# A change to a kernel

A Trainium2 kernel in Tile for eight cores. Each change is traced through the code before it is run; then its result is given, and at the end why.

## The inputs

From the reference program:

~~~python
D_MODEL = 2048
BATCH = 1
SEQ = 256
DEPTH = 1
CHUNK = 64
N_MEM = 256
MIX_WIDTH = D_MODEL
CONV_CH = MIX_WIDTH // 2
CONV_WIDTH = 31
SGU_CH = MIX_WIDTH - CONV_CH
SGU_GROUPS = 8
SGU_GROUP_DIM = SGU_CH // SGU_GROUPS
GMLP_CHUNK = 128
XA_HEADS = 4
XA_HEAD_DIM = D_MODEL // XA_HEADS
D_FF = 5632
MACARON_SCALE = 0.5
RMS_EPS = 1e-6
LN_EPS = 1e-5
kernel_name = "hybrid_conformer_conv_gmlp_macaron"
_drawn_inputs = setup_float32
def setup_float32(seed: int = 0) -> dict:
    key = jax.random.key(0)
    ks = jax.random.split(key, 32)
    L, D, F = DEPTH, D_MODEL, D_FF
    def nrm(k, shape, fan_in):
        return jax.random.normal(k, shape, jnp.float32) * (fan_in ** -0.5)
    def gain(k, shape):
        return 1.0 + 0.05 * jax.random.normal(k, shape, jnp.float32)
    def bias(k, shape, s=0.02):
        return s * jax.random.normal(k, shape, jnp.float32)
    return {
        "x": jax.random.normal(ks[0], (BATCH, SEQ, D), jnp.float32),
        "mem": jax.random.normal(ks[1], (BATCH, N_MEM, D), jnp.float32),
        "ffn1_norm": gain(ks[2], (L, D)),
        "ffn1_w_in": nrm(ks[3], (L, D, 2 * F), D),
        "ffn1_w_out": nrm(ks[4], (L, F, D), F),
        "mix_norm": gain(ks[5], (L, D)),
        "w_mix_in": nrm(ks[6], (L, D, 2 * CONV_CH + 2 * SGU_CH), D),
        "conv_w": nrm(ks[7], (L, CONV_WIDTH, CONV_CH), CONV_WIDTH),
        "conv_b": bias(ks[8], (L, CONV_CH)),
        "conv_ln_g": gain(ks[9], (L, CONV_CH)),
        "conv_ln_b": bias(ks[10], (L, CONV_CH)),
        "sgu_ln_g": gain(ks[11], (L, SGU_CH)),
        "sgu_ln_b": bias(ks[12], (L, SGU_CH)),
        "sgu_w": nrm(ks[13], (L, SGU_GROUPS, GMLP_CHUNK, GMLP_CHUNK), GMLP_CHUNK),
        "sgu_b": 1.0 + 0.1 * jax.random.normal(ks[14], (L, SGU_GROUPS, GMLP_CHUNK), jnp.float32),
        "out_norm_conv": gain(ks[15], (L, CONV_CH)),
        "out_norm_sgu": gain(ks[16], (L, SGU_CH)),
        "w_mix_out": nrm(ks[17], (L, MIX_WIDTH, D), MIX_WIDTH),
        "xattn_norm": gain(ks[18], (L, D)),
        "mem_norm": gain(ks[19], (L, D)),
        "w_q": nrm(ks[20], (L, D, D), D),
        "w_kv": nrm(ks[21], (L, D, 2 * D), D),
        "w_o": nrm(ks[22], (L, D, D), D),
        "ffn2_norm": gain(ks[23], (L, D)),
        "ffn2_w_in": nrm(ks[24], (L, D, 2 * F), D),
        "ffn2_w_out": nrm(ks[25], (L, F, D), F),
        "final_norm": gain(ks[26], (D,)),
    }
def setup_float32(seed=0):
    import zlib
    import numpy as np
    out = dict(_drawn_inputs(seed))
    spreads = {}
    factors = {'conv_b': 2.772,
     'conv_ln_b': 5.714,
     'sgu_ln_g': 3.541,
     'sgu_ln_b': 8.0,
     'xattn_norm': 8.0,
     'mem_norm': 8.0,
     'ffn2_norm': 3.941}
    for name, (base, spread) in spreads.items():
        noise = np.random.default_rng([zlib.crc32(name.encode()), seed]).standard_normal(out[name].shape)
        drawn = base * np.exp(spread * noise) if base else spread * noise
        out[name] = __import__('jax').numpy.asarray(drawn.astype(out[name].dtype))
    for name, factor in factors.items():
        out[name] = (out[name] * factor).astype(out[name].dtype)
    return out
def setup_inputs():
    return {k: jnp.asarray(v).astype(jnp.bfloat16) for k, v in setup_float32(0).items()}
~~~

## The kernel

This version passes the check below. Parts that the changes do not touch are left out, as marked.

~~~python
from contextlib import ExitStack, contextmanager
import concourse.bass as bass
import concourse.tile as tile
from concourse import mybir
from concourse.masks import make_identity
BF = mybir.dt.bfloat16
H = mybir.dt.float16
F32 = mybir.dt.float32
I32 = mybir.dt.int32
ALU = mybir.AluOpType
ACTF = mybir.ActivationFunctionType
AX = mybir.AxisListType
GROUPS = [list(range(8))]
ALL8 = ("core_a", "core_b", "hbm")
D = 2048
KT = 16
FPC = 704
RMS_EPS = 1e-6
LN_EPS = 1e-5
CUTS = [(0, 160), (160, 96)]
def input_shard_spec():
    v = (None, ALL8)
    return {
        "ffn1_w_out": (None, ALL8, None),
        "ffn2_w_out": (None, ALL8, None),
        "mix_norm": v,
        "xattn_norm": v,
        "ffn2_norm": v,
        "final_norm": (ALL8,),
        "conv_w": (None, None, ALL8),
        "conv_b": v,
        "conv_ln_g": v,
        "conv_ln_b": v,
        "sgu_ln_g": v,
        "sgu_ln_b": v,
        "sgu_w": (None, ALL8, None, None),
        "sgu_b": (None, ALL8, None),
        "out_norm_conv": v,
        "out_norm_sgu": v,
        "w_mix_out": (None, None, ALL8),
        "w_q": (None, None, ("core_a", "core_b")),
        "w_o": (None, None, ALL8),
    }
BEHIND = {
    "rs1_0": 6,
    "e2_0": 9.5,
    "e3_0": 5,
    "rs1_1": 4.5,
    "e4_0": 0,
    "e2_1": 1.5,
    "ek": 3,
    "e5_0": 0,
    "e3_1": 3,
    "e4_1": 3,
    "ev0": 0,
    "ev1": 3,
    "e6_0": 0,
    "e5_1": 6,
    "e7_0": 3.5,
    "e6_1": 4.5,
    "e7_1": 40,
}
class Plan:
    def __init__(self, dma):
        self.dma, self.on, self.gate, self.pe_end, self.end = dma, False, 0.0, 0.0, 0.0
        self.free = {"PE": 0.0, "ACT": 0.0, "DVE": 1.0, "Pool": 0.0}
        self.avail, self.arr = {}, {}
    def op(self, eng, name, args, kw):
        if not self.on:
            return
        aps = [a for a in list(args) + list(kw.values()) if hasattr(a, "shape") and hasattr(a, "name")]
        if not aps:
            return
        out = kw.get("out", aps[0])
        ins = [a for a in aps if a is not out]
        outs = [out] + [kw[k] for k in ("accum_out",) if k in kw]
        n = 1
        for d in out.shape[1:]:
            n *= d
        if eng == "PE":
            n = ins[-1].shape[-1] if name == "transpose" else n
            d = n * (0.0021 if ins[-1].dtype == F32 else 0.00052)
        elif eng == "ACT":
            d = 0.1 + n * 0.00083 + (0.09 if len(outs) > 1 else 0.0)
        elif eng == "DVE":
            if name in ("tensor_reduce", "reduce_max"):
                n = 1
                for e in ins[0].shape[1:]:
                    n *= e
            d = 0.07 + n * (0.0006 if out.dtype == H and n > 300 else 0.001)
        else:
            d = 0.55
        t = self.free[eng]
        for a in ins:
            t = max(t, self.avail.get(a.name, 0.0) + 0.13)
        t += d
        self.free[eng] = t
        for o in outs:
            self.avail[o.name] = t if eng != "PE" else t + 0.07
        if eng == "PE":
            self.pe_end = t
        self.end = max(self.end, t)
    def load(self, nm, dur):
        self.dma = max(self.dma, self.gate) + dur
        self.arr[nm] = self.dma + 1.8
    def send(self, nm, dur, src, dst):
        t = max(self.free["Pool"], self.avail.get(src.name, 0.0) + 0.1)
        self.free["Pool"] = t + 0.1
        self.gate = t + 1.0
        self.dma = max(self.dma, t + 0.5) + dur
        self.arr[nm] = self.avail[dst.name] = self.dma + 0.9
    def run(self, threads):
        live = []
        for prio, g in threads:
            wait, pe, tmin = next(g)
            live.append([tmin, prio, pe, g, None])
        now = 0.0
        while live:
            for x in live:
                if x[4] and all(n in self.arr for n in x[4]):
                    x[0], x[4] = max([x[0], now] + [self.arr[n] for n in x[4]]), None
            cand = [
                (max(x[0], self.free["PE"] if x[2] > 0.25 else 0.0), x[1], i) for i, x in enumerate(live) if not x[4]
            ]
            best = None
            for key, prio, i in sorted(cand):
                pe = live[i][2]
                if any(p < prio and live[j][2] > 0 and k < key + pe - 0.5 for k, p, j in cand if j != i):
                    continue
                best = i
                break
            if not cand:
                raise RuntimeError("the plan waits for " + repr([x[4] for x in live]))
            if best is None:
                best = min(cand)[2]
            x = live[best]
            self.end = self.pe_end = max(x[0], 0.0)
            try:
                wait, pe, tmin, *prio = next(x[3])
                now = max(now, x[0])
                x[0], x[2] = self.end if wait > 0.25 else self.pe_end, pe
                if isinstance(tmin, tuple):
                    x[4] = tmin
                else:
                    x[0] = max(x[0], tmin)
                if prio:
                    x[1] = prio[0]
            except StopIteration:
                live.pop(best)
class Eng:
    def __init__(self, eng, name, plan):
        self.eng, self.name, self.plan = eng, name, plan
    def __getattr__(self, attr):
        f = getattr(self.eng, attr)
        def call(*args, **kw):
            self.plan.op(self.name, attr, args, kw)
            return f(*args, **kw)
        return call
def kernel(tc, ins, outs):
    nc = tc.nc
    V, A, G, T, S = nc.vector, nc.scalar, nc.gpsimd, nc.tensor, nc.sync
    ET = mybir.EngineType
    pid_s = S.partition_id()
    pid_v = V.partition_id()
    M = Plan(11.7)
    V, A, G, T = Eng(V, "DVE", M), Eng(A, "ACT", M), Eng(G, "Pool", M), Eng(T, "PE", M)
    with ExitStack() as es:
        es.enter_context(nc.allow_non_contiguous_dma(reason="small vectors"))
        const = es.enter_context(tc.tile_pool(name="const", bufs=1))
        wpool = es.enter_context(tc.tile_pool(name="wpool", bufs=1))
        act = es.enter_context(tc.tile_pool(name="act", bufs=1))
        work = es.enter_context(tc.tile_pool(name="work", bufs=2))
        psA = es.enter_context(tc.tile_pool(name="psA", bufs=5, space=bass.MemoryType.PSUM))
        psB = es.enter_context(tc.tile_pool(name="psB", bufs=3, space=bass.MemoryType.PSUM))
        loads = []
        depth = [3]
        queue = []
        gate = [None]
        def after(i, on, why):
            tc.add_manual_dep(
                i.ins, on.ins.name, mybir.DependencyInfo(mybir.DependencyClass.Sync, mybir.DependencyReason.DATA), reason=why
            )
        def load(out, in_, nm=None):
            i = S.dma_start(out=out, in_=in_)
            if M.on:
                n = 1
                for d in in_.shape:
                    n *= d
                M.load(nm, n * 2 / 330e3 * (2 if in_.shape[-1] < 256 else 1))
            if gate[0] is not None:
                after(i, gate[0], "behind a send")
            elif len(loads) >= depth[0]:
                after(i, loads[-depth[0]], "pace loads")
            loads.append(i)
            return i
        vec1 = const.tile([16, 128], BF, name="vec1")
        S.dma_start(out=vec1[:], in_=ins["ffn1_norm"][0, :].rearrange("(k p) -> k p", p=128))
        xn_t = act.tile([128, 2, D], BF, name="xn", tag="natA")
        xn = [xn_t[:, 0, :], xn_t[:, 1, :]]
        load(xn[0], ins["x"][0, 0:128, :])
        idf = const.tile([128, 128], F32, name="idf")
        make_identity(nc, idf[:])
        idb = const.tile([128, 128], BF, name="idb")
        V.tensor_copy(out=idb[:], in_=idf[:])
        idh = const.tile([128, 128], H, name="idh")
        V.tensor_copy(out=idh[:], in_=idf[:])
        idq = const.tile([128, 128], H, name="idq")
        V.tensor_scalar(idq[:], idf[:], 0.25, None, ALU.mult)
        onesf = const.tile([128, 128], F32, name="onesf")
        V.memset(onesf[:], 1.0)
        onesb = const.tile([128, 128], BF, name="onesb")
        V.memset(onesb[:], 1.0)
        mhalf = const.tile([128, 2], F32, name="mhalf")
        V.memset(mhalf[:], -0.5)
        zero = const.tile([128, 1], F32, name="zero")
        V.memset(zero[:], 0.0)
        oD = const.tile([128, 2], BF, name="oD")
        V.memset(oD[:, 0:1], 1.0 / D)
        V.memset(oD[:, 1:2], 1.0 / 1024)
        vecs = const.tile([64, 128], BF, name="vecs")
        V.memset(vecs[:], 0.0)
        apad = const.tile([128, 30 + 256], H, name="apad")
        V.memset(apad[:, 0:30], 0.0)
        sel = const.tile([128, 64], F32, name="sel")
        V.tensor_scalar(sel[:], idf[:, bass.ds((pid_v % 2) * 64, 64)], 512.0, None, ALU.mult)
        gap = const.tile([1, 1], F32, name="gap")
        dummy = const.tile([128, 1], F32, name="dummy")
        SEG = [(0, 0, 256), (1, 0, 320), (0, 256, 448), (1, 320, 384)]
        OFF = [0, 256, 576, 1024]
        F0 = (0, 128, 320, 448, 576, 256)
        last_out = const.tile([128, D], BF, name="last_out")
        G.memset(last_out[64:128, :], 0.0)
        def ffn_loads(pre, w_in, w_out):
            wv = w_in[0].rearrange("(k p) f -> p k f", p=128)
            win, wout, todo = {}, {}, []
            def one_in(gu, c0, cn, off, kc):
                if kc not in win:
                    win[kc] = wpool.tile([128, 8, 1408], BF, name=f"{pre}win{kc}", tag=f"win{kc}")
                load(
                    win[kc][:, :, off : off + cn],
                    wv[:, kc * 8 : kc * 8 + 8, bass.ds(pid_s * FPC + (gu * 5632 + c0), cn)],
                    f"{pre}in{off}",
                )
            def one_out(k):
                kp = 128 if k < 5 else 64
                t = last_out if k == 5 else wpool.tile([128, D], BF, name=f"{pre}wout{k}", tag=f"wout{k}")
                load(t[:kp, :], w_out[0, F0[k] : F0[k] + kp, :], f"{pre}out{k}")
                wout[k] = t
            for (gu, c0, cn), off in zip(SEG, OFF):
                for kc in range(2):
                    todo.append(lambda gu=gu, c0=c0, cn=cn, off=off, kc=kc: one_in(gu, c0, cn, off, kc))
            for k in range(6):
                todo.append(lambda k=k: one_out(k))
            return win, wout, todo
        win1, wout1, todo = ffn_loads("f1", ins["ffn1_w_in"], ins["ffn1_w_out"])
        todo[0]()
        todo[1]()
        load(xn[1], ins["x"][0, 128:256, :])
        for f in todo[2:]:
            f()
        xs_own = []
        for h in range(2):
            t = const.tile([128, 256], BF, name=f"xso{h}")
            S.dma_start(out=t[:], in_=ins["x"][0, h * 128 : (h + 1) * 128, bass.ds(pid_s * 256, 256)])
            xs_own.append(t)
        wmi = wpool.tile([128, KT, 4, 128], BF, name="wmi")
        wmiv = ins["w_mix_in"][0].rearrange("(k p) f -> p k f", p=128)
        def q_mi(b, c):
            load(wmi[:, c * 8 : c * 8 + 8, b, :], wmiv[:, c * 8 : c * 8 + 8, bass.ds(pid_s * 128 + b * 1024, 128)], f"wmi{b}")
        wkvv = ins["w_kv"][0].rearrange("(k p) f -> p k f", p=128)
        def get(nm, shape, tag, dt=BF):
            if nm not in w:
                w[nm] = wpool.tile(shape, dt, name=nm, tag=tag)
            return w[nm]
        def q_16(nm, tag, v, c):
            load(get(nm, [128, KT, 256], tag)[:, c * 8 : c * 8 + 8, :], v[:, c * 8 : c * 8 + 8, :], nm)
        wmov = ins["w_mix_out"][0].rearrange("(k p) f -> p k f", p=128)
        def q_q(c):
            wqv = ins["w_q"][0].rearrange("(k p) f -> p k f", p=128)
            load(get(f"wq{c}", [128, 4, 512], f"wout{c}")[:], wqv[:, c * 4 : c * 4 + 4, :], "wq")
        wov = ins["w_o"][0].rearrange("(k p) f -> p k f", p=128)
        w = {}
        def two(fn, *a, need=None):
            for c in range(2):
                queue.append((need, lambda c=c: fn(*a, c)))
        def q_mem(h):
            load(memn[:, h, :], ins["mem"][0, h * 128 : (h + 1) * 128, :], f"mem{h}")
        memn = act.tile([128, 2, D], BF, name="memn", tag="natA")
        for c in range(2):
            q_mi(1, c)
        q_mem(0)
        depth[0] = 2
        flags = set()
        two(q_mi, 0)
        queue.append((None, lambda: q_mem(1)))
        two(q_mi, 3)
        two(q_mi, 2)
        two(q_16, "wk", "wk0", wkvv[:, :, bass.ds(pid_s * 256, 256)])
        two(q_16, "wmo", "wk1", wmov)
        two(q_16, "wv", "win0", wkvv[:, :, bass.ds(pid_s * 256 + 2048, 256)], need="inB")
        for c in range(4):
            queue.append(("outB", lambda c=c: q_q(c)))
        two(q_16, "wo", "wk0", wov, need="K")
        vT = const.tile([128, 64], F32, name="vT")
        row = {}
        def gcol(nm, i):
            return vT[:, row[nm] + i : row[nm] + i + 1]
        def rpow(out, ms):
            p, n = ms.shape
            G.tensor_tensor(out, ms, mhalf[0:p, 0:n], ALU.pow)
        def transpose_q(src, gT, dst, h, q):
            pt = psB.tile([128, 4, 128], BF, name="npt", tag="s")
            for j in range(4):
                T.transpose(pt[:, j, :], src[:, (q * 4 + j) * 128 : (q * 4 + j + 1) * 128], idb[:])
            if q % 2 == 0:
                gb = gT[:, q * 4 : q * 4 + 4].unsqueeze(2).to_broadcast([128, 4, 128])
                V.tensor_tensor(dst[:, q * 4 : q * 4 + 4, h * 128 : (h + 1) * 128], pt[:], gb, ALU.mult)
            else:
                for j in range(4):
                    k = q * 4 + j
                    A.activation(dst[:, k, h * 128 : (h + 1) * 128], pt[:, j, :], ACTF.Copy, scale=gT[:, k : k + 1])
        def transpose_g(src, gT, dst, h):
            for q in range(4):
                transpose_q(src, gT, dst, h, q)
        def row_ss(src, r):
            jk = work.tile([128, D], BF, name="nxs", tag="big")
            ss = work.tile([128, 1], F32, name="nss")
            A.activation(jk[:], src, ACTF.Square, scale=D**-0.5, accum_out=ss[:])
            V.tensor_scalar(ss[:], ss[:], RMS_EPS, None, ALU.add)
            rpow(r, ss[:])
# ... lines 331 to 334 left out
        def phase(stream, bufs):
            for nm, (shape, tag) in bufs.items():
                ex[nm] = (work if tag == "big" else act).tile(shape, H, name=nm, tag=tag)
            with tc.collective(
                replica_groups=GROUPS, shared_outs=[ex[n][:] for n in bufs], sems=len(bufs), stream=stream
            ) as c:
                sem.update(zip(bufs, c.sems))
                cur[:] = c, set(bufs), stream
                yield
        def send(nm, src, last, pattern, delta, n):
# ... lines 345 to 359 left out
            while M.dma < end - 0.8:
                j = [j for j, (need, f) in enumerate(queue) if need is None or need in flags]
                if not j:
                    break
# ... lines 364 to 368 left out
        def flush(n):
            for i in range(n):
                if queue:
                    queue.pop(0)[1]()
        def gather(nm, src, last, delta):
            send(nm, src, last, {"repeat": "R p f -> S p R f"}, delta, src.shape[1])
        def a2a(nm, src, last, delta):
            send(nm, src, last, {"rearrange": "R p S f -> S p R f"}, delta, src.shape[2])
        def await_(*nms):
            yield (0, 0, nms)
        def in_mm(win, xk, ps, off):
            for k in range(KT):
                T.matmul(ps, win[k // 8][:, k % 8, off : off + 128], xk(k), start=(k == 0), stop=(k == KT - 1))
        def off_g(f):
            return f * 128 if f < 2 else 640 + (f - 2) * 128
        def off_u(f):
            return 256 + f * 128 if f < 2 else 1024 + (f - 2) * 128
        def new_hid():
            hid = work.tile([128, 6, 128], H, name="hid")
            V.memset(hid[64:128, 5, :], 0.0)
            return hid
        def hid_evac(hid, f, gp, up, Rb):
            n = 128 if f < 5 else 64
            g = work.tile([128, 128], F32, name="ff_g", tag="w512", bufs=8)
            V.tensor_tensor(g[:n, :], gp, Rb[:n, :], ALU.mult)
            u = work.tile([128, 128], F32, name="ff_u", tag="w512", bufs=8)
            V.tensor_tensor(u[:n, :], up, Rb[:n, :], ALU.mult)
            th = work.tile([128, 128], F32, name="ff_th", tag="w512", bufs=8)
            A.activation(th[:n, :], g[:n, :], ACTF.Tanh, scale=0.5)
            V.tensor_tensor(u[:n, :], g[:n, :], u[:n, :], ALU.mult)
            V.scalar_tensor_tensor(hid[:n, f, :], th[:n, :], 1.0, u[:n, :], ALU.add, ALU.mult)
        def ffn_tile(win, xk, Rb, hid, f):
            ps = psA.tile([128, 2, 128], F32, name="ffps", tag="a")
            if f < 5:
                in_mm(win, xk, ps[:, 0, :], off_g(f))
                in_mm(win, xk, ps[:, 1, :], off_u(f))
                hid_evac(hid, f, ps[:, 0, :], ps[:, 1, :], Rb)
            else:
                in_mm(win, xk, ps[:, 0, :], 512)
                hid_evac(hid, f, ps[64:128, 0, :], ps[0:64, 0, :], Rb)
        def sum8(nm, stop):
            ps = psB.tile([128, 2, 128], F32, name="s8ps", tag="s")
            for R in range(8):
                T.matmul(ps[:].rearrange("p c t -> p (c t)"), idq[:], ex[nm][:, R, :], start=(R == 0), stop=(stop and R == 7))
            return ps
        def x_pay(x, gname):
            pay = work.tile([128, 258], H, name="xpay", tag="pay", bufs=3)
            sq = work.tile([128, 2, 128], BF, name="xsq", tag="w512", bufs=8)
            A.activation(sq[:], x[:], ACTF.Square)
            for c in range(2):
                V.tensor_scalar(pay[:, c * 128 : c * 128 + 128], x[:, c, :], gcol(gname, c), None, ALU.mult)
            return pay, sq
        def x_send(pay, sq, nm):
            ps = psB.tile([128, 1], F32, name="ssps", tag="s")
            for c in range(2):
                T.matmul(ps[:], sq[:, c, :], oD[:, 0:1], start=(c == 0), stop=(c == 1))
            last = V.tensor_scalar(pay[:, 256:258].bitcast(F32), ps[:], RMS_EPS / 8, None, ALU.add)
            gather(nm, pay[:], last, 0.9)
        def recv_stat(nm, c0, n):
            st = work.tile([128, n], F32, name=f"rst{n}")
            v = ex[nm][:, :, c0 : c0 + 2 * n].bitcast(F32).rearrange("p r s -> p s r")
            V.tensor_reduce(out=st[:], in_=v, axis=AX.X, op=ALU.add)
            return st
        def row_diag(cols, n):
            dg = work.tile([128, 2, 128], F32, name="bdg", tag="w1k", bufs=5)
            for i in range(n):
                V.tensor_scalar(dg[:, i, :], idf[:], cols[:, i : i + 1], None, ALU.mult)
            return dg
        def spread(dg, n):
            ps = psB.tile([128, 2, 128], F32, name="bps", tag="s")
            T.matmul(ps[:, 0:n, :], onesf[:], dg[:, 0:n, :], start=True, stop=True)
            return ps
        def bcast_rows(cols, n):
            return spread(row_diag(cols, n), n)
        def recv_x(nm):
            st = recv_stat(nm, 256, 1)
            r = work.tile([128, 1], F32, name="rx")
            rpow(r[:], st[:])
            e = ex[nm]
            def xk(k):
                return e[:, k // 2, (k % 2) * 128 : (k % 2) * 128 + 128]
            return xk, r
        def rb_of(r):
            ps = bcast_rows(r, 1)
            Rb = work.tile([128, 128], F32, name="Rb")
            A.copy(Rb[:], ps[:, 0, :])
            return Rb
        x1, x2, x3, x3n, Rx, hid1 = {}, {}, {}, {}, {}, {}
        xT = act.tile([128, KT, 256], H, name="xT", tag="xT")
        g1T = const.tile([128, 16], F32, name="g1T")
        gch = const.tile([128, 1], F32, name="gch")
        diag = const.tile([128, 31, 128], BF, name="diag")
        sbias = const.tile([128, 128], F32, name="sbias")
        swT = const.tile([128, 128], BF, name="swT")
        kown = const.tile([128, 4, 256], H, name="kown")
        Bt = const.tile([128, 8, 256], H, name="Bt")
        def xk1(h):
            return lambda k: xT[:, k, h * 128 : (h + 1) * 128]
        def small_loads():
# ... lines 468 to 482 left out
            def bload(nm, src, n):
                t = const.tile([128, n], BF, name=nm)
                G.dma_start(out=t[:], in_=src.partition_broadcast(128))
                w[nm] = t
            w["sw"] = const.tile([128, 128], BF, name="sw")
            G.dma_start(out=w["sw"][:], in_=ins["sgu_w"][0, 0, :, :])
            for nm, src in [("cb", ins["conv_b"][:, :]), ("sb", ins["sgu_b"][0, :, :])]:
                w[nm] = const.tile([128, 128], BF, name=nm)
# ... lines 491 to 496 left out
        def late_consts():
            pv = psB.tile([128, 64], BF, name="pv", tag="s")
            T.transpose(pv[:], vecs[:], idb[0:64, 0:64])
            V.tensor_copy(out=vT[:], in_=pv[:])
            V.tensor_scalar(gch[:], gcol("gconv", 0), 0.5, None, ALU.mult)
            psw = psB.tile([128, 128], BF, name="psw", tag="s")
            T.transpose(psw[:], w["sw"][:], idb[:])
            V.tensor_copy(out=swT[:], in_=psw[:])
            V.memset(swT[64:128, 0:64], 0.0)
        def sgu_bias():
            pb = psB.tile([128, 128], F32, name="psb", tag="s")
            T.matmul(pb[:], onesb[:], w["sb"][:], start=True, stop=False)
            T.matmul(pb[:], w["slb"][:], swT[:], start=False, stop=True)
            V.tensor_copy(out=sbias[:], in_=pb[:])
        def diags(a, b):
            for k in range(a, b):
                V.tensor_scalar(diag[:, k, :], idb[:], gcol("convw", k), 0.5, ALU.mult, ALU.mult)
        def ffn1_start():
            pv1 = psB.tile([128, 16], BF, name="pv1", tag="s")
            T.transpose(pv1[:], vec1[:], idb[0:16, 0:16])
            V.tensor_copy(out=g1T[:], in_=pv1[:])
            rr = work.tile([128, 2], F32, name="xrr")
            for h in range(2):
                hid1[h] = new_hid()
            ps = {}
            def gates(h, fs):
                for f in fs:
                    ps[h, f] = psA.tile([128, 2, 128], F32, name="ffps", tag="a")
                    in_mm(win1, xk1(h), ps[h, f][:, 0, :], off_g(f))
            def ups(h, fs):
                for f in fs:
                    in_mm(win1, xk1(h), ps[h, f][:, 1, :], off_u(f))
                    hid_evac(hid1[h], f, ps[h, f][:, 0, :], ps[h, f][:, 1, :], Rx[h])
            transpose_g(xn[0], g1T, xT, 0)
            row_ss(xn[0], rr[:, 0:1])
            gates(0, (0, 1))
            transpose_g(xn[1], g1T, xT, 1)
            row_ss(xn[1], rr[:, 1:2])
            small_loads()
            gates(1, (0, 1))
            for h in range(2):
                Rx[h] = rb_of(rr[:, h : h + 1])
            ups(0, (0, 1))
            ups(1, (0, 1))
            gates(0, (2, 3, 4))
            ffn_tile(win1, xk1(0), Rx[0], hid1[0], 5)
            ups(0, (2, 3, 4))
            late_consts()
        def out_first():
            snd = work.tile([128, 16, 128], H, name="rs_send", tag="big")
            ps = []
            for k in range(6):
                yield (0, 1.0, (2.3, 2.3, 4.0, 5.7, 7.8, 8.6)[k])
                if k == 0:
                    ps = [psA.tile([128, 4, 128], F32, name="fops", tag="a") for q in range(4)]
                for ct in range(16):
                    T.matmul(ps[ct // 4][:, ct % 4, :], wout1[k][:, ct * 128 : ct * 128 + 128], hid1[0][:, k, :], start=(k == 0 and ct % 4 == 0), stop=(k == 5 and ct % 4 == 3))
                diags(k * 4, k * 4 + 4)
            last = []
            for q in range(4):
                cp = A.copy if q % 2 == 0 else V.tensor_copy
                last.append(cp(snd[:, q * 4 : q * 4 + 4, :], ps[q][:]))
            a2a("rs1_0", snd[:].rearrange("p (s c) t -> p s (c t)", s=8), last[3], 0)
            yield from chain(0)
        def second():
            for f in (2, 3, 4, 5):
                ps = psA.tile([128, 2, 128], F32, name="ffps", tag="a")
                for i in range(2 if f < 5 else 1):
                    off = 512 if f == 5 else (off_g, off_u)[i](f)
                    for k in range(KT):
                        if k % 8 == 0:
                            yield (0, 0.5, 0)
                        T.matmul(ps[:, i, :], win1[k // 8][:, k % 8, off : off + 128], xk1(1)(k), start=(k == 0), stop=(k == KT - 1))
                yield (1.0, 0, 0)
                if f < 5:
                    hid_evac(hid1[1], f, ps[:, 0, :], ps[:, 1, :], Rx[1])
                else:
                    hid_evac(hid1[1], f, ps[64:128, 0, :], ps[0:64, 0, :], Rx[1])
                yield (0, 0, 0)
                if f == 3:
                    diags(24, 31)
                    sgu_bias()
                if 2 < f < 5:
                    mem_ss(0, f * 2 - 6, f * 2 - 4)
            A.activation(dummy[:], zero[:], ACTF.Gelu)
            flags.add("inB")
            M.arr["inB"] = 0.0
            snd = work.tile([128, 16, 128], H, name="rs_send", tag="big")
            for q in range(4):
                ps = psA.tile([128, 4, 128], F32, name="fops", tag="a")
                for c in range(4):
                    yield (0, 0.4, 0)
                    for k in range(6):
                        T.matmul(ps[:, c, :], wout1[k][:, (q * 4 + c) * 128 : (q * 4 + c + 1) * 128], hid1[1][:, k, :], start=(k == 0), stop=(k == 5))
                yield (1.0, 0, 0)
                last = A.copy(snd[:, q * 4 : q * 4 + 4, :], ps[:])
                mem_ss(1, q, q + 1)
            flags.add("outB")
            M.arr["outB"] = 0.0
            a2a("rs1_1", snd[:].rearrange("p (s c) t -> p s (c t)", s=8), last, 0)
            yield from chain(1)
        mixst = {}
        def chain(h):
            yield from await_(f"rs1_{h}")
            yield (0, 1.1, 0, 0.5 if h else 0)
            ps = sum8(f"rs1_{h}", False)
            for c in range(2):
                T.matmul(ps[:, c, :], xs_own[h][:, c * 128 : (c + 1) * 128], idb[:], start=False, stop=(c == 1))
            x = act.tile([128, 2, 128], F32, name=f"x1_{h}", tag=f"x{h}", bufs=2)
# ... lines 606 to 612 left out
            pg = psA.tile([128, 2, 128], F32, name="mig", tag="a")
# ... lines 614 to 620 left out
            t = work.tile([128, 2, 128], F32, name="mi_t", tag="w1k", bufs=5)
            for b in (1, 0):
                V.tensor_tensor(t[:, b, :], pg[:, b, :], Rb[:], ALU.mult)
            th = work.tile([128, 128], F32, name="mi_th", tag="w512", bufs=8)
            A.activation(th[:], t[:, 1, :], ACTF.Tanh, scale=0.5)
            V.scalar_tensor_tensor(apad[:, 30 + h * 128 : 30 + h * 128 + 128], th[:], 1.0, t[:, 0, :], ALU.add, ALU.mult)
            st = work.tile([128, 4], F32, name="mi_st")
            yield (1.5, 0.5, 0)
            pc = psB.tile([128, 128], F32, name="cps", tag="s")
# ... lines 630 to 634 left out
            cs = work.tile([128, 128], F32, name="mi_cs")
            A.activation(cs[:], pc[:], ACTF.Identity, accum_out=st[:, 0:1])
            jk2 = work.tile([128, 128], F32, name="mi_jk", tag="w512", bufs=8)
            A.activation(jk2[:], cs[:], ACTF.Square, accum_out=st[:, 1:2])
            yield from await_("wmi3")
            yield (0, 0.5, M.arr["wmi3"])
            pu = psA.tile([128, 2, 128], F32, name="miu", tag="a")
# ... lines 642 to 645 left out
            vs = work.tile([128, 128], F32, name="mi_vs")
            A.activation(vs[:], pu[:, 0, :], ACTF.Gelu, scale=r[:], accum_out=st[:, 2:3])
            jk = work.tile([128, 128], F32, name="mi_jk", tag="w512", bufs=8)
            last = A.activation(jk[:], vs[:], ACTF.Square, accum_out=st[:, 3:4])
            if h == 1:
                yield from await_("after p1")
            gather(f"e3_{h}", st[:].bitcast(H), last, 2.6)
            cg = work.tile([128, 128], F32, name="mi_cg", tag="w512", bufs=8)
# ... lines 654 to 656 left out
            mv = work.tile([128, 2, 2], F32, name="mm_mv")
            V.tensor_scalar(mv[:].rearrange("p a b -> p (a b)"), s4[:], 1.0 / 1024, None, ALU.mult)
            mu = mv[:, :, 0]
            var = work.tile([128, 2], F32, name="mm_var")
            V.scalar_tensor_tensor(var[:], mu, -1.0, mu, ALU.mult, ALU.mult)
            V.scalar_tensor_tensor(var[:], mv[:, :, 1], LN_EPS, var[:], ALU.add, ALU.add)
            rs = work.tile([128, 2], F32, name="mm_rs")
            rpow(rs[:], var[:])
            pay = work.tile([128, 260], H, name="ypay", tag="pay", bufs=3)
            vb = work.tile([128, 128], H, name="mm_vb", tag="w512", bufs=8)
            V.tensor_scalar(vb[:], vs[:], mv[:, 1, 0:1], rs[:, 1:2], ALU.subtract, ALU.mult)
            yield from await_("wmi2")
            for k in range(KT):
                if k % 8 == 0:
                    yield (0, 0.5, 0)
                T.matmul(pu[:, 1, :], wmi[:, k, 2, :], xk(k), start=(k == 0), stop=(k == KT - 1))
            us = work.tile([128, 128], F32, name="mi_us")
# ... lines 674 to 676 left out
            nm_ = work.tile([128, 1], F32, name="mm_nm")
            V.scalar_tensor_tensor(nm_[:], mv[:, 0, 0:1], -1.0, rs[:, 0:1], ALU.mult, ALU.mult)
            z = work.tile([128, 128], F32, name="mm_z", tag="w512", bufs=8)
            V.scalar_tensor_tensor(z[:], w["clg"][:], nm_[:], w["clb"][:], ALU.mult, ALU.add)
            V.scalar_tensor_tensor(z[:], cg[:], rs[:, 0:1], z[:], ALU.mult, ALU.add)
            th = work.tile([128, 128], F32, name="mm_th", tag="w512", bufs=8)
            A.activation(th[:], z[:], ACTF.Tanh, scale=0.5)
            y2 = work.tile([128, 128], H, name="mm_y2", tag="w512", bufs=8)
            V.scalar_tensor_tensor(y2[:], th[:], 1.0, z[:], ALU.add, ALU.mult)
            sst = work.tile([128, 2], F32, name="mm_ss")
            jk = work.tile([128, 128], F32, name="mi_jk", tag="w512", bufs=8)
            A.activation(jk[:], y2[:], ACTF.Square, scale=0.5 / 32, accum_out=sst[:, 0:1])
            yield (0, 0.2, 0)
            pm = psB.tile([128, 128], F32, name="mmps", tag="s")
            T.matmul(pm[:], vb[:], swT[:], start=True, stop=True)
            yb = work.tile([128, 128], F32, name="mm_yb", tag="w512", bufs=8)
            V.scalar_tensor_tensor(yb[:], pm[:], gcol("slg", 0), sbias[:], ALU.mult, ALU.add)
            V.tensor_tensor(yb[:], yb[:], us[:], ALU.mult)
            sq = work.tile([128, 128], BF, name="mm_sq", tag="w512", bufs=8)
# ... lines 696 to 700 left out
            pss = psB.tile([128, 1], F32, name="ssps", tag="s")
            T.matmul(pss[:], sq[:], oD[:, 1:2], start=True, stop=True)
            pt = psB.tile([128, 128], H, name="mmpt", tag="s")
# ... lines 704 to 707 left out
            gather(f"e4_{h}", pay[:], last, 1.4)
            yield from await_("wmo")
            yield (0, 0.5, max(M.arr[f"e4_{h}"], M.arr["wmo"]))
            e = ex[f"e4_{h}"]
            st = recv_stat(f"e4_{h}", 256, 2)
            r = work.tile([128, 2], F32, name="mo_r")
            rpow(r[:], st[:])
            ps = [psA.tile([128, 2, 128], F32, name="mops", tag="a") for b in range(2)]
            x = act.tile([128, 2, 128], F32, name=f"x2_{h}", tag=f"x{h}", bufs=2)
            t = work.tile([128, 2, 2, 128], F32, name="mo_t", tag="w2k")
            for b in range(2):
                for c in range(2):
# ... lines 720 to 723 left out
                    if (c, b) == (0, 1):
                        pb = bcast_rows(r, 2)
                        Rb = work.tile([128, 2, 128], F32, name="mo_Rb", tag="w1k", bufs=5)
# ... lines 727 to 731 left out
            x2[h] = x
            pay, sq = x_pay(x, "xattn")
            yield (3.6, 0.1, ("after p1",))
            x_send(pay, sq, f"e5_{h}")
            yield from await_("wq")
            yield (0.5, 0.5, max(M.arr[f"e5_{h}"] + 0.5, M.arr["wq"]))
            nm = f"e5_{h}"
            e = ex[nm]
            xq = work.tile([128, KT, 64], H, name="xq", tag="w2k")
            src = e[:, :, 0:256].rearrange("p r (j t) -> p r j t", j=2)
            for j in range(2):
                V.tensor_copy(out=xq[:].rearrange("p (r j) t -> p r j t", j=2)[:, :, j, :], in_=src[:, :, j, bass.ds((pid_v % 2) * 64, 64)])
            st = recv_stat(nm, 256, 1)
            psq = psA.tile([128, 4, 64], F32, name="atq", tag="a")
            for dt in range(4):
                if dt:
                    yield (0, 0.5, 0)
                for k in range(KT):
                    T.matmul(psq[:, dt, :], w[f"wq{k // 4}"][:, k % 4, dt * 128 : dt * 128 + 128], xq[:, k, :], start=(k == 0), stop=(k == KT - 1))
            flags.add(f"q{h}")
            if h == 1:
                flush(2)
            ps1 = psB.tile([64, 1], F32, name="atp1", tag="s")
            T.matmul(ps1[:], sel[:], st[:], start=True, stop=True)
            qT = work.tile([128, 4, 64], H, name="qT", tag="w512", bufs=8)
            V.tensor_copy(out=qT[:], in_=psq[:])
            yield (1.0, 0.4, ("kown",))
            pss = psB.tile([64, 256], F32, name="atps", tag="s")
            for dt in range(4):
                T.matmul(pss[:], qT[:, dt, :], kown[:, dt, :], start=(dt == 0), stop=(dt == 3))
            r = work.tile([64, 1], F32, name="at_r")
            V.tensor_copy(out=r[:], in_=ps1[:])
            rpow(r[:], r[:])
            mx = work.tile([64, 1], F32, name="at_mx")
            V.reduce_max(out=mx[:], in_=pss[:], axis=AX.X)
            nb = work.tile([64, 1], F32, name="at_nb")
            V.tensor_scalar(nb[:], mx[:], r[:], -1.0, ALU.mult, ALU.mult)
            ee = work.tile([64, 256], F32, name="at_e", tag="w1k", bufs=5)
            sm = work.tile([64, 1], F32, name="at_sm")
            A.activation(ee[:], pss[:], ACTF.Exp, bias=nb[:], scale=r[:], accum_out=sm[:])
            rc = work.tile([64, 1], F32, name="at_rc")
            V.reciprocal(out=rc[:], in_=sm[:])
            P = work.tile([64, 256], H, name="at_P", tag="w512", bufs=8)
            V.tensor_scalar(P[:], ee[:], rc[:], None, ALU.mult)
            yield (2.3, 0.2, 0)
            pt = psB.tile([128, 2, 64], H, name="atpt", tag="s")
            for mt in range(2):
                T.transpose(pt[:, mt, :], P[:, mt * 128 : mt * 128 + 128], idh[0:64, 0:64])
            pay = work.tile([128, 128], H, name="ppay", tag="pay", bufs=3)
            last = V.tensor_copy(out=pay[:], in_=pt[:].rearrange("p a b -> p (a b)"))
            gather(f"e6_{h}", pay[:], last, 1.0)
            yield (0, 1.1, M.arr[f"e6_{h}"])
            if h == 0:
                yield from await_("B")
            e = ex[f"e6_{h}"][:].rearrange("p (hh tq) (mt t) -> p hh tq mt t", tq=2, mt=2)
            ps = psA.tile([128, 2, 128], F32, name="aops", tag="a")
            for c in range(2):
                i = 0
                for hh in range(4):
                    for mt in range(2):
                        T.matmul(ps[:, c, :], Bt[:, hh * 2 + mt, c * 128 : c * 128 + 128], e[:, hh, :, mt, :], start=(i == 0), stop=(i == 7))
                        i += 1
            x = act.tile([128, 2, 128], F32, name=f"x3_{h}", tag=f"x{h}", bufs=2)
            V.tensor_tensor(x[:], ps[:], x2[h][:], ALU.add)
            x3[h] = x
            pay, sq = x_pay(x, "ffn2")
            yield (1.2, 0.2, ("after p2",) if h == 1 else 0)
            x_send(pay, sq, f"e7_{h}")
            pt = psB.tile([128, 2, 128], F32, name="x3p", tag="s")
            for c in range(2):
                T.transpose(pt[:, c, :], x[:, c, :], idf[:])
            t = act.tile([128, 256], F32, name=f"x3n_{h}")
            A.copy(t[:], pt[:].rearrange("p c t -> p (c t)"))
            x3n[h] = t
            yield (0, 0.1, M.arr[f"e7_{h}"] + 0.3, 5 + h)
            xk, r = recv_x(f"e7_{h}")
            hid = new_hid()
            for f in (0, 1, 5, 2, 3, 4):
                need = f"f2in{256 if f < 2 else 576 if f == 5 else 1024}"
                yield from await_(need)
                ps = psA.tile([128, 2, 128], F32, name="ffps", tag="a")
                for i in range(2 if f < 5 else 1):
                    off = 512 if f == 5 else (off_g, off_u)[i](f)
                    for k in range(KT):
                        if k % 8 == 0:
                            yield (0, 0.5, 0)
                        T.matmul(ps[:, i, :], win2[k // 8][:, k % 8, off : off + 128], xk(k), start=(k == 0), stop=(k == KT - 1))
                if f == 0:
                    Rb2 = rb_of(r)
                yield (1.0, 0, 0)
                if f < 5:
                    hid_evac(hid, f, ps[:, 0, :], ps[:, 1, :], Rb2)
                else:
                    hid_evac(hid, f, ps[64:128, 0, :], ps[0:64, 0, :], Rb2)
            if h == 1:
                yield from finish_cut(hid)
                return
            snd = work.tile([128, D], H, name="rs_send", tag="big")
            yield from await_("f2out3")
            for q in (0, 2):
                yield (0.2, 1.6, M.arr["f2out3"])
                ps = [psA.tile([128, 512], F32, name="fops2", tag="a") for g in range(2)]
                order = [(k, g) for k in (0, 1, 5, 2, 3, 4) for g in range(2)]
                if q:
                    order.sort(key=lambda kg: kg[1])
                for i, (k, g) in enumerate(order):
                    if i == 6:
                        yield (0.2, 1.6, 0)
                    c = (q + g) * 512
                    T.matmul(ps[g][:], hid[:, k, :], wout2[k][:, c : c + 512], start=(k == 0), stop=(k == 4))
                    if k == 4:
                        last = A.copy(snd[:, c : c + 512], ps[g][:])
            yield (0, 0, 0)
            a2a(f"rs2_{h}", snd[:].rearrange("p (s c) -> p s c", s=8), last, 1.1)
            yield (0, 0, M.arr[f"rs2_{h}"])
            ps = sum8(f"rs2_{h}", True)
            x4 = work.tile([128, 256], F32, name="x4", tag="w1k", bufs=5)
            V.tensor_tensor(x4[:], ps[:].rearrange("p c t -> p (c t)"), x3n[h][:], ALU.add)
            pay = work.tile([128, 258], H, name="fpay", tag="pay", bufs=3)
            jk = work.tile([128, 256], BF, name="fjk", tag="w512", bufs=8)
            ss = work.tile([128, 1], F32, name="fss")
            A.activation(jk[:], x4[:], ACTF.Square, scale=D**-0.5, accum_out=ss[:])
            V.tensor_tensor(pay[:, 0:256], x4[:], w["gfin"][:], ALU.mult)
            last = V.tensor_scalar(pay[:, 256:258].bitcast(F32), ss[:], RMS_EPS / 8, None, ALU.add)
            gather(f"e9_{h}", pay[:], last, 3.0)
            yield (0, 0, M.arr[f"e9_{h}"])
            st = recv_stat(f"e9_{h}", 256, 1)
            r = work.tile([128, 1], F32, name="fr")
            rpow(r[:], st[:])
            o = work.tile([128, 8, 256], BF, name="fo", tag="big")
            V.tensor_scalar(o[:], ex[f"e9_{h}"][:, :, 0:256], r[:], None, ALU.mult)
            S.dma_start(out=outs[0][0, h * 128 : (h + 1) * 128, :], in_=o[:].rearrange("p r c -> p (r c)"))
        def finish_cut(hid):
            snd = work.tile([128, D], H, name="rs_send", tag="big")
            yield from await_("f2out3")
            yield (0.2, 4.0, M.arr["f2out3"])
            for j, (c0, n) in enumerate(CUTS):
                if j:
                    yield (0, 2.4, 0)
                part = snd[:, c0 * 8 : (c0 + n) * 8].rearrange("p (s c) -> p s c", s=8)
                per = 512 // n
                groups = [(g, min(8, g + per)) for g in range(0, 8, per)]
                ps = [psA.tile([128, b - a, n], F32, name="fops2", tag="a") for a, b in groups]
                order = [(k, g) for k in (0, 1, 5, 2, 3, 4) for g in range(len(groups))]
                if j:
                    order.sort(key=lambda kg: kg[1])
                for i, (k, g) in enumerate(order):
                    a, b = groups[g]
                    rhs = wout2[k][:].rearrange("p (s c) -> p s c", s=8)[:, a:b, c0 : c0 + n]
                    T.matmul(ps[g][:], hid[:, k, :], rhs, start=(k == 0), stop=(k == 4))
                    if j and k == 4 and g < len(groups) - 1:
                        A.copy(part[:, a:b, :], ps[g][:])
                if j:
                    m = (a + b) // 2
                    V.tensor_copy(out=part[:, a:m, :], in_=ps[-1][:, 0 : m - a, :])
                    last = A.copy(part[:, m:b, :], ps[-1][:, m - a : b - a, :])
                else:
                    for g, (a, b) in enumerate(groups):
                        last = (A.copy, V.tensor_copy)[g % 2](part[:, a:b, :], ps[g][:])
                a2a("rs2_1" + "ab"[j], part, last, 0)
            ss = work.tile([128, 2], F32, name="fss2")
            for j, (c0, n) in enumerate(CUTS):
                c = "ab"[j]
                yield (0, 0, M.arr[f"rs2_1{c}"])
                ps = psB.tile([128, n], F32, name="s8ps", tag="s")
                for R in range(8):
                    T.matmul(ps[:], idq[:], ex[f"rs2_1{c}"][:, R, :], start=(R == 0), stop=(R == 7))
                x4 = work.tile([128, n], F32, name=f"x4{c}", tag="w1k", bufs=5)
                V.tensor_tensor(x4[:], ps[:], x3n[1][:, c0 : c0 + n], ALU.add)
                pay = work.tile([128, n + 2 * j], H, name="fpay", tag="pay", bufs=3)
                jk = work.tile([128, n], BF, name="fjk", tag="w512", bufs=8)
# ... lines 903 to 910 left out
            r = work.tile([128, 1], F32, name="fr")
            rpow(r[:], st[:])
            o = work.tile([128, 8, 256], BF, name="fo", tag="big")
# ... lines 914 to 918 left out
        def kv_mm(wk_, ps, dt, c):
            for k in range(c * 4, c * 4 + 4):
                T.matmul(ps[:, dt, :], wk_[:, k, dt * 128 : dt * 128 + 128], w["memT"][:, k, :], start=(k == 0), stop=(k == KT - 1))
        msm = const.tile([128, 2, 4], F32, name="msm")
        def mem_ss(h, a, b):
            for q in range(a, b):
                jk = work.tile([128, 512], BF, name="msq", tag="w1k", bufs=5)
                A.activation(jk[:], memn[:, h, q * 512 : q * 512 + 512], ACTF.Square, scale=D**-0.5, accum_out=msm[:, h, q : q + 1])
        def memory():
            yield (0, 0, 13.0)
            yield from await_("inB")
            memT = act.tile([128, KT, 256], H, name="memT", tag="xT")
            w["memT"] = memT
            w["rm"] = work.tile([128, 2], F32, name="mrr")
            for q in range(8):
                if q == 4:
                    yield from await_("mem1")
                yield (0.3, 0.28, 0)
                transpose_q(memn[:, q // 4, :], vT[:, row["mem"] : row["mem"] + 16], memT, q // 4, q % 4)
            yield from await_("outB")
            V.tensor_reduce(out=w["rm"][:], in_=msm[:], axis=AX.X, op=ALU.add)
            V.tensor_scalar(w["rm"][:], w["rm"][:], RMS_EPS, None, ALU.add)
            rpow(w["rm"][:], w["rm"][:])
            yield (1.0, 0, 0)
            dg = row_diag(w["rm"], 2)
            yield (1.0, 0.6, 0)
            pb = spread(dg, 2)
            w["Rm"] = Rm = work.tile([128, 256], F32, name="Rm", tag="Rm", bufs=1)
            A.copy(Rm[:], pb[:].rearrange("p a t -> p (a t)"))
            M.arr["Rm"] = 0.0
            yield (0, 0, ("wk",), 1.5)
            yield from kv(0)
            yield from await_("ek")
            h2 = (pid_v // 2) * 2
            V.tensor_copy(out=kown[:].rearrange("p (a b) m -> p a (b m)", a=2), in_=ex["ek"][:, bass.ds(h2, 2), :])
            M.arr["kown"] = M.end
        def values():
            yield (0, 0, 16.0)
            yield from await_("wv", "Rm")
            yield from kv(1)
            yield from make_B()
        def kv(b):
            t = work.tile([128, 2, 256], H, name="kvt")
            if b == 0:
                ps = psA.tile([128, 2, 256], F32, name="kvps", tag="a")
            for dt in range(2):
                if b == 1:
                    ps = psA.tile([128, 2, 256], F32, name="kvps", tag="a")
                for c in range(4):
                    yield (0, 0.53, 0)
                    kv_mm(w["wk" if b == 0 else "wv"], ps, dt, c)
                if b == 1:
                    if dt == 1:
                        flags.add("V")
                    last = V.tensor_tensor(t[:, dt, :], ps[:, dt, :], w["Rm"][:], ALU.mult)
                    yield from await_("after p1")
                    gather(f"ev{dt}", t[:, dt, :], last, 0)
            if b == 0:
                flags.add("K")
                last = V.tensor_tensor(t[:], ps[:], w["Rm"][:].unsqueeze(1).to_broadcast([128, 2, 256]), ALU.mult)
                yield from await_("after p1")
                gather("ek", t[:].rearrange("p d m -> p (d m)"), last, 1.3)
        def make_B():
            yield from await_("ev0", "ev1", "wo")
            yield (0, 1.0, max(M.arr["ev0"], M.arr["ev1"], M.arr["wo"]))
            for hh in range(4):
                ps = psA.tile([128, 2, 256], F32, name="Bps", tag="a")
                for mt in range(2):
                    i = 0
                    for R in (2 * hh, 2 * hh + 1):
                        for dt in range(2):
                            T.matmul(ps[:, mt, :], ex[f"ev{dt}"][:, R, mt * 128 : mt * 128 + 128], w["wo"][:, R * 2 + dt, :], start=(i == 0), stop=(i == 3))
                            i += 1
                A.copy(Bt[:, hh * 2 : hh * 2 + 2, :], ps[:])
                if hh < 3:
                    yield (0, 1.0, 0)
            M.arr["B"] = M.end
            flags.add("B")
        SCHED = [
            ("p1", {
                "rs1_0": ([128, 8, 256], "s0"),
                "rs1_1": ([128, 8, 256], "s1"),
                "e2_0": ([128, 8, 258], "s2"),
                "e2_1": ([128, 8, 258], "s3"),
                "e3_0": ([128, 8, 8], "t0"),
                "e4_0": ([128, 8, 260], "s4"),
            }),
            ("p2", {
                "e3_1": ([128, 8, 8], "t1"),
                "ek": ([128, 8, 512], "natA"),
                "ev0": ([128, 8, 256], "big"),
                "ev1": ([128, 8, 256], "big"),
                "e5_0": ([128, 8, 258], "s5"),
                "e4_1": ([128, 8, 260], "s0"),
                "e6_0": ([128, 8, 128], "u0"),
                "e5_1": ([128, 8, 258], "s1"),
                "e7_0": ([128, 8, 258], "s2"),
                "e6_1": ([128, 8, 128], "u1"),
            }),
            ("p3", {
                "e7_1": ([128, 8, 258], "s3"),
                "rs2_0": ([128, 8, 256], "s4"),
                "e9_0": ([128, 8, 258], "s5"),
                "rs2_1a": ([128, 8, CUTS[0][1]], "s0"),
                "rs2_1b": ([128, 8, CUTS[1][1]], "s1"),
                "e9_1a": ([128, 8, CUTS[0][1]], "natA"),
                "e9_1b": ([128, 8, CUTS[1][1] + 2], "u0"),
            }),
        ]
        open_ctx = []
        def ensure(nm):
            while nm not in ex:
                if open_ctx:
                    open_ctx.pop().__exit__(None, None, None)
                stream, bufs = SCHED.pop(0)
                c = phase(stream, bufs)
                c.__enter__()
                open_ctx.append(c)
        win2, wout2, todo2 = ffn_loads("f2", ins["ffn2_w_in"], ins["ffn2_w_out"])
        queue += [(("V", "inB")[i % 2], f) for i, f in enumerate(todo2[:8])] + [("q1" if k < 4 else "outB", f) for k, f in enumerate(todo2[8:])]
        with tc.manual_schedule():
            ffn1_start()
            M.on, M.free["PE"], M.free["DVE"] = True, 2.2, 3.0
            M.run([(0, out_first()), (2, second()), (1, memory()), (2.5, values())])
            open_ctx.pop().__exit__(None, None, None)
~~~

## The check

Each version is built for the chip and then run in the instruction-level simulator with its race detector on. The run must end, and the outputs must be finite and agree with the reference within bounds. A version can fail by a data race, a semaphore race, a deadlock, NaN or inf, wrong values, a read of memory that it has not written, or a refusal by the build. The simulator fills memory that was never written with NaN and refuses most reads of bytes that still belong to an earlier tile. Tile gives a tile its slot at its first write; tiles of one tag take their slots in the order in which the code first writes them, while other ready work may be reordered; a deadlock over slots is found when the kernel is built.

## Change 1, to the kernel above

~~~diff
--- before.py
+++ after.py
@@ -50,7 +50,7 @@
     "e2_1": 1.5,
     "ek": 3,
     "e5_0": 0,
-    "e3_1": 3,
+    "e3_1": 0,
     "e4_1": 3,
     "ev0": 0,
     "ev1": 3,
@@ -1039,5 +1039,5 @@
         with tc.manual_schedule():
             ffn1_start()
             M.on, M.free["PE"], M.free["DVE"] = True, 2.2, 3.0
-            M.run([(0, out_first()), (2, second()), (1, memory()), (2.5, values())])
+            M.run([(0, out_first()), (2, second()), (1, memory()), (1.7, values())])
             open_ctx.pop().__exit__(None, None, None)
~~~

### Trace

1. The diff, hunk by hunk. Hunk 1 sets `BEHIND["e3_1"]` from 3 to 0. This is the load time that `send` may queue on `S` behind the `e3_1` exchange. It touches the order of loads into `wpool` tags `wk0`, `win0`, `win1` and `wout0..4`, but no shape. Hunk 2 sets the priority of `values()` from 2.5 to 1.7 in `M.run`. It can move `kvps` (psA tag `a`, 5 slots), `kvt`, the sends `ev0`/`ev1`, and `Bps`.

2. Hunk 2: does `values()` now overtake `second()` at priority 2? Its first step is `yield (0, 0, 16.0)`, which does no work. Next comes `await_("wv", "Rm")`. `M.arr["Rm"] = 0.0` is written in `memory()` after `await_("outB")`, and `outB` is set by `second()` after its fourth `fops` evacuation. So no `kvps` matmul can be traced until `second()` has only the `rs1_1` send and `chain(1)` left. What can differ earlier is only the moment at which the empty first step is taken, which shifts `now`.

3. Ranks once `Rm` exists: `chain(0)` has 0, and `chain(1)` gets 0.5 from `yield (0, 1.1, 0, 0.5 if h else 0)` until `e2_1` is sent, then 2 again. `memory()` has 1.5 from `yield (0, 0, ("wk",), 1.5)`. At 1.7 `values()` is still below `chain(0)` and `memory()`, as it was at 2.5, but no longer below `chain(1)` at rank 2. After e7 the chains drop to 5 and 6, below both numbers. While `chain(1)` awaits `rs1_1` at rank 2 its planned PE time is 0, and the blocking test demands `live[j][2] > 0`, so it blocked nobody. The order of work can therefore change where `chain(1)` is at rank 2.

4. Could psA run out if `kvps` moves? Tag `a` has 5 slots. `out_first` takes 4 and `second` 1, which fills it, but `values()` cannot be active then. Later, `kv(1)` holds one `kvps` across its yields, `kv(0)` holds one, `chain(1)` may hold `miu`, and `chain(0)` two `mops`: 1+1+1+2 = 5. With both chains at `mops` and `ek` already evacuated, the sum is 4+1 = 5. Each `Bps` is filled and copied with no yield between. Six would need both pairs of `mops` live beside both `kvps`; part of the `mops` lines is left out. Ranks against `chain(0)` and `memory()` are the same; the changed order against `chain(1)` could offer a new route to that overlap.

5. Exchange buffers: `ev0` and `ev1` use tag `big` (2 slots), and `ek` uses `natA` over `memn`. Can p2 open too early? `values()` does `await_("after p1")` before each `gather`, `chain(1)` before `e3_1`, and `kv(0)` before `ek`. p1 contains `rs1_0` and `rs1_1`, so both `rs_send` tiles have been given to sends. `memn` is read by `mem_ss` before `rs1_1`, and by the transposes before `Rm`. That is the same gating as before the change. The next `big` tile, the `rs_send` of `chain(0)`, comes after `await_("B")`, hence after the last read of `ev0`/`ev1`.

6. Hunk 1: with 0, the loop `while M.dma < end - 0.8` behind `e3_1` should pull few or no entries; the definition of `end` is left out. Is some awaited load then never issued? One pair of halves for `wo` is 2 x 262144 x 2 / 330e3, about 3.2 us. Later sends still allow `e4_1` 3, `ev1` 3, `e5_1` 6, `e7_0` 3.5, `e6_1` 4.5 and `e7_1` 40. `wo` needs flag `K`, added just before the `ek` send. `make_B` waits for `wo`, but `ek`, `ev1` and `e4_1` do not wait for `B`. The f2 loads total about 17.5 + 8.7 = 26 us, under the 40 behind `e7_1`, and `e7_1` awaits none of them.

7. `flush(2)` at h = 1 pops without testing flags. Could a delayed queue give it an unready entry? An entry in front would be `wo` (K), f2 input (`V`/`inB`) or f2 output (`q1`, just set). Should `V` be unset, that load would wait on tag `win0` for the reads of `wv`; `wv` lies earlier in the queue, so those matmuls need nothing behind it on `S`. A stall, no cycle.

8. Data order: each moved DMA still writes a whole tile that its consumers name, through `get` or `win`/`wout`, and `await_` demands the plan entry before the consumers are traced. Tile derives the semaphores from those accesses. No operand, shape or size changes, so the build sees the same SBUF total.

9. Weighing: the riskiest movement is the later `wo` load into `wk0`, over `wk`. The `K` flag and `await_("ev0", "ev1", "wo")` close it. A slot cycle in psA is possible only on an unseen overlap. The forecast is a pass.

Verdict before the run: it passes the check (chance of passing: 86 in 100).

### Result

The version read memory that it had not written, or went out of bounds.

~~~text
concourse.bass_interp.WorkerFailure: Worker process crashed during simulation: 1 (exit code 1), 2 (exit code 1), 3 (exit code 1), 4 (exit code 1), 5 (exit code 1), 6 (exit code 1), 7 (exit code 1), 8 (exit code 1)
Worker 1 raised RuntimeError: Attempt to read data for sbuf tensor f2win1_1549 (id: 182) accessed memory that's potentially conflicting with
- f1win1_154 (line 238, id: 24)
(The other workers' errors are in this exception's `raised`, and on stderr.)
~~~

## Trying a fix

The message says a read of f2win1 touched bytes still held by f1win1: part of that tile was unwritten when the matmul was traced. Step 8 trusted await_ here. one_in gives both halves, kc 0 and 1, the one name f"{pre}in{off}", and M.load enters it at the first. After flag V, a kc 0 entry stands before its kc 1 partner. With BEHIND["e3_1"] at 0 the queue lags, so likely a send stopped between them and the FFN2 loop read win2[1] too early. The wait must cover both halves. Separate names are needed, since flags V and inB let either half come first. The halves of wmi, wk, wmo, wv and wo and the quarters of wq share names too; they go in order, so the last names them. f2out3 covers neither f2out4 nor f2out5.

~~~diff
--- before.py
+++ after.py
@@ -240,5 +240,5 @@
                     win[kc][:, :, off : off + cn],
                     wv[:, kc * 8 : kc * 8 + 8, bass.ds(pid_s * FPC + (gu * 5632 + c0), cn)],
-                    f"{pre}in{off}",
+                    f"{pre}in{off}_{kc}",
                 )
             def one_out(k):
@@ -267,5 +267,5 @@
         wmiv = ins["w_mix_in"][0].rearrange("(k p) f -> p k f", p=128)
         def q_mi(b, c):
-            load(wmi[:, c * 8 : c * 8 + 8, b, :], wmiv[:, c * 8 : c * 8 + 8, bass.ds(pid_s * 128 + b * 1024, 128)], f"wmi{b}")
+            load(wmi[:, c * 8 : c * 8 + 8, b, :], wmiv[:, c * 8 : c * 8 + 8, bass.ds(pid_s * 128 + b * 1024, 128)], f"wmi{b}" if c == 1 else None)
         wkvv = ins["w_kv"][0].rearrange("(k p) f -> p k f", p=128)
         def get(nm, shape, tag, dt=BF):
@@ -274,9 +274,9 @@
             return w[nm]
         def q_16(nm, tag, v, c):
-            load(get(nm, [128, KT, 256], tag)[:, c * 8 : c * 8 + 8, :], v[:, c * 8 : c * 8 + 8, :], nm)
+            load(get(nm, [128, KT, 256], tag)[:, c * 8 : c * 8 + 8, :], v[:, c * 8 : c * 8 + 8, :], nm if c == 1 else None)
         wmov = ins["w_mix_out"][0].rearrange("(k p) f -> p k f", p=128)
         def q_q(c):
             wqv = ins["w_q"][0].rearrange("(k p) f -> p k f", p=128)
-            load(get(f"wq{c}", [128, 4, 512], f"wout{c}")[:], wqv[:, c * 4 : c * 4 + 4, :], "wq")
+            load(get(f"wq{c}", [128, 4, 512], f"wout{c}")[:], wqv[:, c * 4 : c * 4 + 4, :], "wq" if c == 3 else None)
         wov = ins["w_o"][0].rearrange("(k p) f -> p k f", p=128)
         w = {}
@@ -809,5 +809,5 @@
             for f in (0, 1, 5, 2, 3, 4):
                 need = f"f2in{256 if f < 2 else 576 if f == 5 else 1024}"
-                yield from await_(need)
+                yield from await_(need + "_0", need + "_1")
                 ps = psA.tile([128, 2, 128], F32, name="ffps", tag="a")
                 for i in range(2 if f < 5 else 1):
@@ -828,5 +828,5 @@
                 return
             snd = work.tile([128, D], H, name="rs_send", tag="big")
-            yield from await_("f2out3")
+            yield from await_("f2out3", "f2out5")
             for q in (0, 2):
                 yield (0.2, 1.6, M.arr["f2out3"])
@@ -864,5 +864,5 @@
         def finish_cut(hid):
             snd = work.tile([128, D], H, name="rs_send", tag="big")
-            yield from await_("f2out3")
+            yield from await_("f2out3", "f2out5")
             yield (0.2, 4.0, M.arr["f2out3"])
             for j, (c0, n) in enumerate(CUTS):
~~~

Each FFN2 matmul is now traced only after both halves of its columns are queued, so its read finds written bytes. The new risk is a plan that waits forever: chain(0) can stop until e7_1, but chain(1) reaches e7_1 without it, and the 40 there exceeds the 26 us of f2 loads. The first wait holds no PSUM tile, and two hid slots serve two chains. A moved order could still disturb left-out lines; a pass is likely. Chance of passing: 82 in 100.

The patched version passed the check.

The run confirms that the patch mends this failure; the patched version was not run on a chip. The patch cures the fault: every FFN2 input read is traced only after both halves are queued. That a send stopped between the two halves of one segment is inferred: the message names `f2win1` alone, and part of the loop in `send` is left out. The renamed mixer and attention loads and the `f2out5` waits were not tested alone. That they "go in order" guesses at the left-out pops in `send`. `chain(1)` still reads `Bt` with no wait: `await_("B")` stands under `if h == 0`.

## Why change 1 failed

The deciding rule comes from the code: `run` releases a waiter when `all(n in self.arr for n in x[4])`, so a wait is only as strong as its names. In the first kernel the same lines stood, protected only by pacing that placed both halves before the reads. Neither edit was run alone.

A chip would be harmed: the load is traced after the matmul, so Tile orders it behind that read, and the matmul multiplies first-FFN weights.

The trace in hindsight. Step 8 went wrong: "`await_` demands the plan entry before the consumers are traced" is true of the names that are awaited, but it assumed one entry per load. Step 8 is also false in saying that each moved DMA writes "a whole tile": `one_in` writes one segment of one half, and `q_16` writes half a tile. Step 9 repeats the fault: `two` queues `wo` as two loads, both named `wo` in the failing version, so `await_("ev0", "ev1", "wo")` could be met by the first alone and did not close that risk. The patched version gives the name to the last half alone.

Step 6 recounted the loads correctly (about 17.5 + 8.7 us) but asked only whether they are eventually issued. "`e7_1` awaits none of them" misses that `chain(0)` may begin its second FFN after `e7_0`, before the 40 us behind `e7_1` are spent.

Step 4's list is incomplete: `psq` in tag `a` is also held across `yield (0, 0.5, 0)`, as are the `ffps` tiles of the second FFN. No run showed a psA cycle there; the patched version does not alter those lines.

To carry over. When a change shifts a paced load queue, check that every awaited name stands for all the loads its reader touches: a name shared by two loads is met by the first, and only luck in the pacing puts the second before the read.
